# A change to a kernel

A Trainium2 kernel in Tile. Each change is traced through the code before it is run; then its result is given, and at the end why.

## The inputs

From the reference program:

~~~python
D_MODEL = 1024
BATCH = 1
SEQ = 512
DEPTH = 2
D_MIX = D_MODEL
CHUNK = 128
A_GROUPS = 4
A_WIDTH = D_MIX // 4
A_HEAD = A_WIDTH // A_GROUPS
B_GROUPS = 4
B_WIDTH = D_MIX // 4
CONV_W = 3
C_HEADS = 4
C_WIDTH = D_MIX // 2
C_HEAD = C_WIDTH // C_HEADS
ROPE_BASE = 10000.0
D_PROJ = 2 * A_WIDTH + 3 * B_WIDTH + 4 * C_WIDTH
D_FF = 2816
MACARON = 0.5
EPS = 1e-6
N_EVEN = (DEPTH + 1) // 2
N_ODD = DEPTH // 2
POOL_DIM = D_MODEL // 2
POOL_WINDOWS = (2, 4, 8, 16)
N_POOL_GROUPS = len(POOL_WINDOWS)
POOL_GROUP_DIM = POOL_DIM // N_POOL_GROUPS
MLA_HEADS = 8
QK_NOPE_DIM = 64
QK_ROPE_DIM = 32
QK_DIM = QK_NOPE_DIM + QK_ROPE_DIM
V_HEAD_DIM = 64
Q_LORA_RANK = 256
KV_LORA_RANK = 128
Q_BLOCK = 128
EVEN_IN_DIM = POOL_DIM + Q_LORA_RANK + KV_LORA_RANK + QK_ROPE_DIM
EVEN_MIX_DIM = POOL_DIM + MLA_HEADS * V_HEAD_DIM
LRU_WIDTH = D_MODEL
LRU_HEADS = 4
LRU_HEAD_DIM = LRU_WIDTH // LRU_HEADS
CONV_WIDTH = 4
LRU_C = 8.0
MEM_TOKENS = 256
MEM_HEADS = 4
RMS_EPS = 1e-6
def setup_inputs(seed=0):
    out = dict(first_inputs(seed))
    for name, value in second_inputs(seed + 1).items():
        if name != "x":
            out[name + "_2"] = value
    return out
def setup_inputs(seed=0):
    import zlib
    import numpy as np
    out = dict(_drawn_inputs(seed))
    spreads = {}
    factors = {'ev_norm_2': 4.138,
     'ev_pool_scale_2': 4.693,
     'ev_q_norm_2': 8.0,
     'ev_kv_norm_2': 8.0,
     'od_norm_2': 4.72,
     'od_b_rgate_2': 8.0,
     'od_b_igate_2': 8.0,
     'xa_norm_x_2': 8.0,
     'xa_norm_mem_2': 8.0,
     'ffn_norm_2': 3.138,
     'final_norm_2': 2.792}
    for name, (base, spread) in spreads.items():
        noise = np.random.default_rng([zlib.crc32(name.encode()), seed]).standard_normal(out[name].shape)
        drawn = base * np.exp(spread * noise) if base else spread * noise
        out[name] = __import__('jax').numpy.asarray(drawn.astype(out[name].dtype))
    for name, factor in factors.items():
        out[name] = (out[name] * factor).astype(out[name].dtype)
    return out
~~~

## The kernel

This version passes the check below. Parts that the changes do not touch are left out, as marked.

~~~python
import math
from contextlib import ExitStack
import numpy as np
import concourse.bass as bass
import concourse.tile as tile
from concourse import mybir
from concourse._compat import with_exitstack
F32 = mybir.dt.float32
F32R = mybir.dt.float32r
I32 = mybir.dt.int32
AF = mybir.ActivationFunctionType
ALU = mybir.AluOpType
AX = mybir.AxisListType
P = 128
S = 512
D = 1024
KC = D // P
NF = 22
PARTS = (range(0, 8), range(8, 15), range(15, 22))
M = 256
EPS = 1e-6
WINDOWS = (2, 4, 8, 16)
PAD = 16
_COLS = {}
_NCOL = 0
# ... lines 26 to 44 left out
def kernel_body(ctx: ExitStack, tc: tile.TileContext, A, out):
    nc = tc.nc
    V, SC, T, G = nc.vector, nc.scalar, nc.tensor, nc.gpsimd
    MUL, ADD, SUB, MAX, MIN = ALU.mult, ALU.add, ALU.subtract, ALU.max, ALU.min
    cp = ctx.enter_context(tc.tile_pool(name="cp", bufs=1))
    wp = ctx.enter_context(tc.tile_pool(name="wp", bufs=1))
    pp = ctx.enter_context(tc.tile_pool(name="pp", bufs=1))
    sp = ctx.enter_context(tc.tile_pool(name="sp", bufs=2))
    ps_p = ctx.enter_context(tc.tile_pool(name="ps_p", bufs=8, space=bass.MemoryType.PSUM))
    uid = [0]
    lab = ['i']
    def nm(s):
        uid[0] += 1
        return f"{s}_{lab[0]}_{uid[0]}"
    def page(tag, dt=F32, n=S):
        return pp.tile([P, n], dt, tag=tag, name=nm(tag))
    def scr(i, n=S):
        return sp.tile([P, n], F32, tag=f"s{i}", name=nm(f"s{i}"))
    def small(tag, n, bufs=2):
        return sp.tile([P, n], F32, tag=tag, name=nm(tag), bufs=bufs)
    def psum(n=S):
        return ps_p.tile([P, n], F32, tag="ps", name=nm("ps"))
    def const(name, n, dt=F32):
        t = cp.tile([P, n], dt, tag=name, name=name)
        nc.sync.dma_start(t, A[name])
        return t
    x = [cp.tile([P, S], F32, tag=f"x{k}", name=f"x{k}") for k in range(KC)]
    nc.sync.dma_start(x[0], A["x"][:, 0, :])
    cols = const("cols", _NCOL)
    ones = cp.tile([P, P], F32, tag="ones", name="ones")
    G.memset(ones, 1.0)
    late = {}
    def col(name, i=0):
        j = _COLS[name] + i
        return cols[:, j:j + 1]
    def load_late():
        for n, k in (("c_ident", P), ("c_neg", P), ("c_rope", 3), ("c_corr", 4 * PAD)):
            late[n] = const(n, k)
    def tt(o, a, b, op):
        V.tensor_tensor(o, a, b, op=op)
    def weight(src, n):
        raw = wp.tile([P, 1024], F32, tag="wr", name=nm("wr"), bufs=3)
        nc.sync.dma_start(raw[:, :n], src)
        hi = wp.tile([P, 1024], F32R, tag="wh", name=nm("wh"), bufs=5)
        lo = wp.tile([P, 1024], F32R, tag="wl", name=nm("wl"), bufs=5)
        SC.activation(hi[:, :n], raw[:, :n], AF.Copy)
        tt(lo[:, :n], raw[:, :n], hi[:, :n].bitcast(F32), SUB)
        return hi, lo
    def split(hi, lo, src):
        SC.activation(hi, src, AF.Copy)
        tt(lo, src, hi.bitcast(F32), SUB)
    def split_scaled(hi, lo, src, g):
        SC.activation(hi, src, AF.Identity, scale=g)
        V.scalar_tensor_tensor(lo, src, g, hi.bitcast(F32), op0=MUL, op1=SUB)
    def mm3(ps, a, b, start, stop):
        T.matmul(ps, lhsT=a[0], rhs=b[0], start=start, stop=False)
        T.matmul(ps, lhsT=a[0], rhs=b[1], start=False, stop=False)
        T.matmul(ps, lhsT=a[1], rhs=b[0], start=False, stop=stop)
    def mm(ps, a, b, start=True, stop=True):
        T.matmul(ps, lhsT=a, rhs=b, start=start, stop=stop)
    def chunk(w, k, n=P, base=0):
        return w[0][:, base + k * n:base + (k + 1) * n], w[1][:, base + k * n:base + (k + 1) * n]
    def project(srcs, rhs, kcs, n=S):
        ws = [weight(s, len(kcs) * P) for s in srcs]
        pss = [psum(n) for _ in srcs]
        for i, k in enumerate(kcs):
            for w, ps in zip(ws, pss):
                mm3(ps, chunk(w, k), rhs[k], i == 0, i == len(kcs) - 1)
        return pss
    def project_rows(src2, lhs, toks):
        pss = [psum(256) for _ in toks]
        for half in range(2):
            w = weight(src2[half], 1024)
            for t, ps in zip(toks, pss):
                for k4 in range(4):
                    k = half * 4 + k4
                    a = (lhs[k][0][:, t * P:(t + 1) * P], lhs[k][1][:, t * P:(t + 1) * P])
                    mm3(ps, a, chunk(w, k4, 256), k == 0, k == KC - 1)
        return pss
    def project_steps(src, rhs, kcs, step, done):
        w, ps = weight(src, len(kcs) * P), psum()
        for i, k in enumerate(kcs):
            mm3(ps, chunk(w, k), rhs[k], i == 0, i == len(kcs) - 1)
            if i == len(kcs) - 1:
                done(ps)
            elif i % step == step - 1:
                yield
    class Pipe:
        def __init__(self):
            self.live = []
        def round(self, unit=None):
            self.live = [u for u in self.live if next(u, self) is not self]
            if unit is not None and next(unit, self) is not self:
                self.live.append(unit)
        def flush(self):
            while self.live:
                self.round()
# ... lines 142 to 145 left out
        V.scalar_tensor_tensor(o, t1, 1.5, y0, op0=ADD, op1=MUL)
    class Norm:
        def __init__(self, dim, n=S):
            self.dim, self.n, self.acc = dim, n, None
        def add(self, src):
            if self.acc is None:
                self.acc = sp.tile([P, self.n], F32, tag="acc", name=nm("acc"), bufs=1)
                SC.activation(self.acc, src, AF.Square)
            else:
                sq = scr(0, self.n)
                SC.activation(sq, src, AF.Square)
                tt(self.acc, self.acc, sq, ADD)
        done = None
        def get(self):
            if self.done is None:
                self.done = self.finish()
            return self.done
        def finish(self, o=None):
            n = self.n
            ps = psum(n)
            mm(ps, ones, self.acc)
            v, y0, t0, t1 = scr(0, n), scr(1, n), scr(2, n), scr(3, n)
            V.tensor_scalar(v, ps, 1.0 / self.dim, EPS, op0=MUL, op1=ADD)
            if o is None:
                o = sp.tile([P, S], F32, tag="rstd", name=nm("rstd"), bufs=2)[:, :n]
            rsqrt_of(o, v, t0, t1, y0)
            return o
    def to_cols(r, n, tag="rcol"):
        ps = psum(n)
        for j in range(n):
            mm(ps[:, j:j + 1], r[:, j * P:(j + 1) * P], late["c_ident"][:, 0:1])
        o = small(tag, n)
        V.tensor_copy(o, ps)
        return o
    def xg_tile(k, part, dt=F32R, n=S):
        return pp.tile([P, n], dt, tag=f"X{k}{part}", name=nm("xg"))
    def a_tile(k):
        return (pp.tile([P, S], F32R, tag=f"A{k}h", name=nm("ah")),
                pp.tile([P, S], F32R, tag=f"A{k}l", name=nm("al")))
    class State:
        xg = None
        norm = None
    st = State()
    def norm_chunk(k, gname):
        if k == 0:
            st.norm = Norm(D)
            st.xg = [None] * KC
        if gname is not None:
            st.xg[k] = (xg_tile(k, "h"), xg_tile(k, "l"))
            split_scaled(st.xg[k][0], st.xg[k][1], x[k], col(gname, k))
        st.norm.add(x[k])
    def x_update(m, ps, coef, gname):
        V.scalar_tensor_tensor(x[m], ps, coef, x[m], op0=MUL, op1=ADD)
        norm_chunk(m, gname)
    def project_out(src, ys, kcs, gname):
        lab[0] = lab[0] + "O"
        for ms in ((0, 1), (2,), (3,), (4,), (5,), (6,), (7,)):
            for m, ps in zip(ms, project([src[m] for m in ms], ys, kcs)):
                x_update(m, ps, 1.0, gname)
        return st.norm
    def final_norm(gname, r):
        r = r.get()
        for k in range(KC):
            V.scalar_tensor_tensor(x[k], x[k], col(gname, k), r, op0=MUL, op1=MUL)
    def phase(n):
        lab[0] = n
    def ffn(rstd, w_gate, w_up, w_down, coef, gname, hook=None):
        base = lab[0]
        for pi, part in enumerate(PARTS):
            lab[0] = base + f"gu{pi}"
            if pi == 1 and hook is not None:
                hook()
            ys = []
            for i, f in enumerate(part):
                pg, pu = project([w_gate[f], w_up[f]], st.xg, range(KC))
                r = rstd.get()
                gs, sl, us, a = scr(0), scr(1), scr(2), scr(3)
                tt(gs, pg, r, MUL)
                SC.activation(sl, gs, AF.Silu)
                tt(us, pu, r, MUL)
                tt(a, us, sl, MUL)
                y = a_tile(i)
                split(y[0], y[1], a)
                ys.append(y)
            n = len(part)
            lab[0] = base + f"dn{pi}"
            for m in range(KC):
                ps, = project([w_down[m][:, part[0] * P:(part[-1] + 1) * P]], ys, range(n))
                if pi < len(PARTS) - 1:
                    V.scalar_tensor_tensor(x[m], ps, coef, x[m], op0=MUL, op1=ADD)
                else:
                    x_update(m, ps, coef, gname)
        return st.norm
    def first_mixer(l, rstd):
        w = A["w_in"][l]
        wv = A["w_in_v"][l]
        ys = [None] * KC
        vtok = [page(f"P{12 + j}") for j in range(4)]
        for half in range(2):
            pss = project_rows(wv[1 + half], st.xg, range(4))
            if half == 0:
                rstd = rstd.get()
                rcol = to_cols(rstd, 4)
                crs, srs = page("P0"), page("P1")
                for name, t in (("c_cos", crs), ("c_sin", srs)):
                    c = scr(0)
                    nc.sync.dma_start(c, A[name])
                    tt(t, c, rstd, MUL)
            for j in range(4):
                SC.activation(vtok[j][:, half * 256:(half + 1) * 256], pss[j], AF.Identity,
                              scale=rcol[:, j:j + 1])
        def rotated(ps, tag):
            a, b, o = scr(0), scr(1), page(tag)
            tt(a, ps, crs, MUL)
            tt(b[0:64], ps[64:128], srs[64:128], MUL)
            tt(b[64:128], ps[0:64], srs[0:64], MUL)
            tt(o, a, b, ADD)
            return o
        def retention(h):
            e = h % 2
            dec = page(f"P{16 + e}")
            nc.sync.dma_start(dec, A["c_dec"][h])
            pq, pk = project([w[10 + h], w[14 + h]], st.xg, range(KC))
            qT = rotated(pq, f"P{2 + 2 * e}")
            kT = rotated(pk, f"P{3 + 2 * e}")
            pg, = project([w[22 + h]], st.xg, range(KC))
            gs, sg = scr(0), page(f"P{6 + e}")
            tt(gs, pg, rstd, MUL)
            SC.activation(sg, gs, AF.Silu)
            yield
# ... lines 276 to 305 left out
        def gate_values():
            vg = [page("P18"), page("P19")]
            stats, mv = small("stats", 96), small("mv", 32)
            pss = project_rows(wv[0], st.xg, range(4))
            for j in range(4):
                v = vg[j // 2][:, (j % 2) * 256:(j % 2) * 256 + 256]
                SC.activation(v, pss[j], AF.Gelu_apprx_tanh, scale=rcol[:, j:j + 1])
                for g in range(4):
                    i = 4 * j + g
                    V.bn_stats(stats[:, 6 * i:6 * i + 6], v[:, g * 64:(g + 1) * 64])
                    V.bn_aggr(mv[:, 2 * i:2 * i + 2], stats[:, 6 * i:6 * i + 6])
            rs = inv_std(mv, 16)
            for j in range(4):
                v = vg[j // 2][:, (j % 2) * 256:(j % 2) * 256 + 256]
                for g in range(4):
                    i = 4 * j + g
                    V.tensor_scalar(v[:, g * 64:(g + 1) * 64], v[:, g * 64:(g + 1) * 64],
                                    mv[:, 2 * i:2 * i + 1], rs[:, i:i + 1], op0=SUB, op1=MUL)
            wsr, ws, bb, tri = page("P0"), page("P1"), page("P17"), scr(0, P)
            nc.sync.dma_start(wsr, A["ws"][l])
            nc.sync.dma_start(tri, A["c_tri"])
            nc.sync.dma_start(bb, A["bs"][l])
            for g in range(4):
                tt(ws[:, g * P:(g + 1) * P], wsr[:, g * P:(g + 1) * P], tri, MUL)
            gate.update(vg=vg, ws=ws, bb=bb)
            yield
        def gate_units(c):
            pu, = project([w[c]], st.xg, range(KC))
            gs, u = scr(0), page(f"P{2 + c}")
            tt(gs, pu, rstd, MUL)
            SC.activation(u, gs, AF.Gelu_apprx_tanh)
            yield
            vg, ws, bb = gate["vg"], gate["ws"], gate["bb"]
            sv = scr(1)
            for e in range(2):
                g = 2 * c + e
                ps = psum()
                for n in range(4):
                    mm(ps[:, n * P:(n + 1) * P],
                       vg[n // 2][:, (n % 2) * 256 + c * P:(n % 2) * 256 + (c + 1) * P],
                       ws[:, g * P:(g + 1) * P])
                r = slice(64 * e, 64 * e + 64)
                V.scalar_tensor_tensor(
                    sv[r].rearrange("p (n t) -> p n t", n=4),
                    ps[r].rearrange("p (n t) -> p n t", n=4),
                    col(f"vn{l}", c)[r],
                    bb[r, g * P:(g + 1) * P].unsqueeze(1).to_broadcast([64, 4, P]),
                    op0=MUL, op1=ADD)
            y = scr(2)
            tt(y, u, sv, MUL)
            ys[c] = a_tile(c)
            split(ys[c][0], ys[c][1], y)
        def short_conv(c):
            px, pc = project([w[8 + c], w[6 + c]], st.xg, range(KC))
            a, b = scr(0), scr(1)
            tt(a, px, rstd, MUL)
            tt(b, pc, rstd, MUL)
            z = padded("zp")
            tt(z[:, PAD:], a, b, MUL)
            y = scr(2)
            for i in range(3):
                src, wcol = z[:, PAD - 2 + i:PAD - 2 + i + S], col(f"conv{l}", 2 * i + c)
                if i == 0:
                    V.tensor_scalar(y, src, wcol, None, op0=MUL)
                else:
                    V.scalar_tensor_tensor(y, src, wcol, y, op0=MUL, op1=ADD)
            pb, = project([w[4 + c]], st.xg, range(KC))
            a, y2 = scr(0), scr(3)
            tt(a, pb, rstd, MUL)
            tt(y2, a, y, MUL)
            ys[2 + c] = a_tile(2 + c)
            split(ys[2 + c][0], ys[2 + c][1], y2)
            yield
        pipe = Pipe()
        for u in [retention(h) for h in range(4)] + [gate_values(), gate_units(0), gate_units(1),
                                                     short_conv(0), short_conv(1)]:
            pipe.round(u)
        pipe.flush()
        return project_out(A["w_out"][l], ys, (4, 5, 6, 7, 0, 1, 2, 3), f"ffn2{l}")
    def padded(tag):
        z = sp.tile([P, PAD + S], F32, tag=tag, name=nm(tag), bufs=2)
        G.memset(z[:, :PAD], 0.0)
        return z
    def inv_std(mv, n):
# ... lines 390 to 392 left out
        return o
    def mem_prep(l):
        raws, mg = [], []
        for i in range(2):
# ... lines 397 to 399 left out
        acc = page("P15")
# ... lines 401 to 414 left out
        ps = psum(M)
# ... lines 416 to 423 left out
    def mem_kv(l, mg, r):
        rcol = to_cols(r, 2, "mcol")
        kk = [page(f"P{12 + i}") for i in range(4)]
        K = [kk[c // 2][:, (c % 2) * M:(c % 2 + 1) * M] for c in range(KC)]
        vv = [[page(f"P{16 + 2 * i + j}") for j in range(2)] for i in range(2)]
        kv[l] = (K, vv)
        for c in range(KC):
            ps, = project([A["xa_k"][l][c]], mg, range(KC), M)
            tt(K[c], ps, r, MUL)
            yield
        for q in range(4):
            pss = project_rows(A["xa_v"][l][q], mg, range(2))
            for i in range(2):
                SC.activation(vv[i][q // 2][:, (q % 2) * 256:(q % 2 + 1) * 256], pss[i], AF.Identity,
                              scale=rcol[:, i:i + 1])
            yield
    kv = {}
    def softmax_rows(ps, e, scale):
        mx, nb, sm, rc = (small(t, 1, 4) for t in ("mx", "nb", "sm", "rc"))
        V.reduce_max(out=mx, in_=ps, axis=AX.X)
        V.tensor_scalar(nb, mx, -scale, None, op0=MUL)
        SC.activation(e, ps, AF.Exp, bias=nb, scale=scale, accum_out=sm)
        V.reciprocal(rc, sm)
        V.tensor_scalar(e, e, rc, None, op0=MUL)
    def cross(l, rstd, gname):
        K, vv = kv[l]
        q, ys = {}, [None] * KC
        def query(c):
            def done(ps):
                q[c] = page(f"P{c}")
                tt(q[c], ps, rstd.get(), MUL)
            yield from project_steps(A["xa_q"][l][c], st.xg, range(KC), 4, done)
        def queries():
            for c in range(KC):
                yield from query(c)
                yield
        def unit(h, t, pT):
            ps = psum(M)
            for d in range(2):
                mm(ps, q[2 * h + d][:, t * P:(t + 1) * P], K[2 * h + d], d == 0, d == 1)
            e = scr(t % 2, M)
            softmax_rows(ps, e, 1.0 / 16.0)
            yield
            yield
            pt = psum(M)
            for m in range(2):
                T.transpose(pt[:, m * P:(m + 1) * P], e[:, m * P:(m + 1) * P], late["c_ident"])
            SC.activation(
                pT.rearrange("p (m q) -> p m q", m=2)[:, :, t * P:(t + 1) * P],
                pt.rearrange("p (m q) -> p m q", m=2), AF.Copy)
            if t == 3:
                yield
                for d in range(2):
                    c = 2 * h + d
                    po = psum()
                    for m in range(2):
                        mm(po, vv[m][c // 4][:, (c % 4) * P:(c % 4 + 1) * P], pT[:, m * S:(m + 1) * S],
                           m == 0, m == 1)
                    ys[c] = a_tile(c)
                    split(ys[c][0], ys[c][1], po)
        qs = queries()
        for _ in range(5):
            next(qs, None)
        pipe = Pipe()
        for h in range(4):
            pT = page(f"B{h % 2}", n=1024)
            for t in range(4):
                pipe.round(unit(h, t, pT))
                next(qs, None)
        pipe.flush()
        return project_out(A["xa_o"][l], ys, range(KC), gname)
    def even_mixer(rstd, gname):
        w = A["ev_w_in"]
        pcq = project([w[4], w[5]], st.xg, range(KC))
        rstd = rstd.get()
        pos, ang, k0, k1 = scr(0), scr(1), scr(2), scr(3)
        posi = sp.tile([P, S], I32, tag="acc", name=nm("posi"), bufs=1)
        nc.sync.dma_start(posi, A["pos"])
        V.tensor_copy(pos, posi)
        V.tensor_scalar(ang, pos, late["c_rope"][:, 0:1], None, op0=MUL)
        V.tensor_scalar(k0, ang, 1.0 / (2.0 * math.pi), late["c_rope"][:, 1:2], op0=MUL, op1=ADD)
        big = 1.5 * 2.0 ** 23
        V.tensor_scalar(k1, k0, big, big, op0=ADD, op1=SUB)
        rem = 2.0 * math.pi
        for bits in (7, 7, 7, None):
            c = rem if bits is None else math.floor(rem * 2.0 ** (bits - 1 - math.floor(math.log2(rem)))) \
                / 2.0 ** (bits - 1 - math.floor(math.log2(rem)))
            rem -= c
            V.scalar_tensor_tensor(ang, k1, -c, ang, op0=MUL, op1=ADD)
        V.tensor_scalar(ang, ang, late["c_rope"][:, 2:3], 3.1415925, op0=ADD, op1=MIN)
        V.tensor_scalar(ang, ang, -3.1415925, None, op0=MAX)
        tab = page("P2")
        SC.activation(tab, ang, AF.Sin)
        nq = Norm(256)
        cq = []
        for c in range(2):
            t = scr(1)
            tt(t, pcq[c], rstd, MUL)
            pair = (page(f"P{5 + 2 * c}", F32R), page("P6" if c == 0 else "P0", F32R))
            split_scaled(pair[0], pair[1], t, col("qn", c))
            nq.add(t)
            cq.append(pair)
        pkv, pkr0 = project([w[6], w[7]], st.xg, range(KC))
        rq = nq.finish(page("P4"))
        qtab = page("P3")
        tt(qtab, tab, rq, MUL)
        t = scr(1)
        tt(t, pkv, rstd, MUL)
        ckb = page("B0", F32R, 1024)
        ck = (ckb[:, 0:S], ckb[:, S:2 * S])
        split_scaled(ck[0], ck[1], t, col("kvn"))
        nkv = Norm(128)
        nkv.add(t)
        ktab, kt = scr(1), scr(2)
        tt(ktab, tab, rstd, MUL)
        tt(kt, pkr0, ktab, MUL)
        ys = [None] * KC
        pw = page("B1", n=1024)
        nc.sync.dma_start(pw[:, :512], A["pool_w"])
        def pool(g, ps):
            win = WINDOWS[g]
            z = padded("zp")
            tt(z[:, PAD:], ps, rstd, MUL)
            cur, lo, step = z, 0, 1
            while step < win:
                nxt = sp.tile([P, PAD + S], F32, tag="zq", name=nm("zq"), bufs=2)
                lo += step
                tt(nxt[:, lo:], cur[:, lo:], cur[:, lo - step:PAD + S - step], ADD)
                cur, step = nxt, 2 * step
            tt(cur[:, PAD:2 * PAD], cur[:, PAD:2 * PAD], late["c_corr"][:, g * PAD:(g + 1) * PAD], MUL)
            pooled = xg_tile(5 + g // 2, "hl"[g % 2], F32)
            V.scalar_tensor_tensor(pooled, cur[:, PAD:], 1.0 / win, z[:, PAD:], op0=MUL, op1=SUB)
            return pooled
        def pool_out(g, pooled):
            ps = psum()
            mm(ps, pw[:, g * P:(g + 1) * P], pooled)
            ys[g] = a_tile(g)
            split_scaled(ys[g][0], ys[g][1], ps, col("ps", g))
        pu = project([w[0], w[1]], st.xg, range(KC))
        rkv = nkv.finish(page("P1"))
        pkr, dup = psum(), scr(3, P)
        nc.sync.dma_start(dup, A["c_dup"])
        mm(pkr, dup, kt)
        pu += project([w[2], w[3]], st.xg, range(KC))
        rkc = to_cols(rkv, 4)
        kh = [xg_tile(i // 2 * 3, "hl"[i % 2], F32) for i in range(4)]
        for t in kh:
            SC.activation(t[64:128], pkr[64:128], AF.Copy)
        vt = [xg_tile(1 + j // 2, "hl"[j % 2], F32) for j in range(4)]
        wv = weight(A["kv_v"], 512)
        for j in range(4):
            ps = psum()
            mm3(ps, (ck[0][:, j * P:(j + 1) * P], ck[1][:, j * P:(j + 1) * P]),
                (wv[0][:, :512], wv[1][:, :512]), True, True)
            SC.activation(vt[j], ps, AF.Identity, scale=rkc[:, j:j + 1])
        wk = weight(A["kv_k"], 512)
        scale = 96.0 ** -0.5
        qh, po, wqs = {}, {}, {}
        def prepare(h):
            pr, e = divmod(h, 2)
            if e == 0:
                pk = psum()
                mm3(pk, chunk(wk, pr), ck, True, True)
                a = 2 * (pr % 2)
                tt(kh[a][0:64], pk[0:64], rkv[0:64], MUL)
                tt(kh[a + 1][0:64], pk[64:128], rkv[64:128], MUL)
                wqs[pr] = weight(A["q_up"][pr], 512)
            pq = psum()
            for c in range(2):
                mm3(pq, chunk(wqs[pr], 2 * e + c), cq[c], c == 0, c == 1)
            qh[h] = xg_tile(4, "hl"[e], F32)
            tt(qh[h], pq, qtab, MUL)
        def unit(h, t):
            pr, e = divmod(h, 2)
            n = (t + 1) * P
            ps = psum(n)
            mm(ps, qh[h][:, t * P:n], kh[h % 4][:, :n])
            tt(ps[:, t * P:n], ps[:, t * P:n], late["c_neg"], ADD)
            ex = scr(t % 2, n)
            softmax_rows(ps, ex, scale)
            yield
            yield
            pt = psum(n)
            for j in range(t + 1):
                T.transpose(pt[:, j * P:(j + 1) * P], ex[:, j * P:(j + 1) * P], late["c_ident"])
            pts = scr(2 + t % 2, n)
            SC.activation(pts, pt, AF.Copy)
            yield
            if e == 0 and t == 0:
                po[pr] = psum()
            for j in range(t + 1):
                mm(po[pr][64 * e:64 * e + 64, t * P:n], vt[j][:, h * 64:(h + 1) * 64],
                   pts[:, j * P:(j + 1) * P], j == 0, j == t)
            if e == 1 and t == 3:
                ys[4 + pr] = a_tile(4 + pr)
                split(ys[4 + pr][0], ys[4 + pr][1], po[pr])
        prepare(0)
        pooled = [pool(g, pu[g]) for g in range(2)]
        prepare(1)
        pooled += [pool(g, pu[g]) for g in range(2, 4)]
        pipe = Pipe()
        for h in range(8):
            for t in range(4):
                pipe.round(unit(h, t))
                if t == 1 and 1 <= h < 7:
                    prepare(h + 1)
                if h == 0:
                    pool_out(t, pooled[t])
        pipe.flush()
        return project_out(A["ev_w_out"], ys, range(KC), gname)
    def odd_mixer(rstd, gname):
        w = A["od_w_in"]
        posi = sp.tile([P, S], I32, tag="acc", name=nm("posi"), bufs=1)
        nc.sync.dma_start(posi, A["pos"])
        pos, reset = scr(0), page("P16")
        V.tensor_copy(pos, posi)
        V.tensor_scalar(reset, pos, 0.0, 1e33, op0=ALU.is_equal, op1=MUL)
# ... lines 641 to 644 left out
        SC.activation(e, a, AF.Exp, scale=-1.0)
        V.tensor_scalar(a, e, 2.0, None, op0=ADD)
# ... lines 647 to 655 left out
        V.scalar_tensor_tensor(s8, s8, 2.0, a, op0=MUL, op1=ADD)
        V.tensor_scalar(c8, s8, -8.0, -1e-30, op0=MUL, op1=MIN)
        V.tensor_scalar(c8n, c8, -1.0, None, op0=MUL)
        xt = [page(f"P{i}") for i in (4, 5, 6, 7, 12, 13, 14, 15)]
        ys = [None] * KC
        def branch(h):
            cs = (2 * h, 2 * h + 1)
            for c, ps in zip(cs, project([w[8 + c] for c in cs], st.xg, range(KC))):
                z = padded("zp")
                tt(z[:, PAD:], ps, rstd.get(), MUL)
                for i in range(4):
                    src = z[:, PAD - 3 + i:PAD - 3 + i + S]
                    wcol = col("oconv", 8 * i + c)
                    if i == 0:
                        SC.activation(xt[c], src, AF.Identity, scale=wcol, bias=col("ocb", c))
                    else:
                        V.scalar_tensor_tensor(xt[c], src, wcol, xt[c], op0=MUL, op1=ADD)
                ys[c] = a_tile(c)
                split(ys[c][0], ys[c][1], xt[c])
            yield
            wg = weight(A["od_gates"][h], 1024)
            ri = []
            for gate in range(2):
                for m in range(2):
                    ps = psum()
                    for k in range(2):
                        mm3(ps, chunk(wg, 4 * gate + 2 * m + k), ys[2 * h + k], k == 0, k == 1)
                    t = page(f"P{2 * gate + m}")
                    SC.activation(t, ps, AF.Sigmoid, bias=col("obi" if gate else "obr", 2 * h + m))
                    ri.append(t)
            for m in range(2):
                c = 2 * h + m
                r, i = ri[m], ri[2 + m]
                tt(r, r, reset, ADD)
                a, th, a2, m2 = scr(0), scr(1), scr(2), scr(3)
                SC.activation(a, r, AF.Exp, scale=c8[:, c:c + 1])
                SC.activation(th, r, AF.Tanh, scale=c8n[:, c:c + 1])
                SC.activation(a2, a, AF.Square)
                SC.activation(a2, a2, AF.Identity, bias=1.0)
                V.scalar_tensor_tensor(m2, th, 0.0, a2, op0=MAX, op1=MUL)
                SC.activation(m2, m2, AF.Sqrt)
                tt(i, i, xt[c], MUL)
                tt(i, i, m2, MUL)
                V.tensor_tensor_scan(xt[c], a, i, 0.0, op0=MUL, op1=ADD)
        def gated(c):
            ps, = project([w[c]], st.xg, range(KC))
            gs, ge, y = scr(0), scr(1), scr(2)
            tt(gs, ps, rstd.get(), MUL)
            SC.activation(ge, gs, AF.Gelu_apprx_tanh)
            tt(y, ge, xt[c], MUL)
            ys[c] = a_tile(c)
            split(ys[c][0], ys[c][1], y)
        pipe = Pipe()
        for h in range(4):
            pipe.round(branch(h))
        ps4 = gated(0)
        pipe.flush()
        for c in range(1, KC):
            gated(c)
        m = mem_prep(1)
        return project_out(A["od_w_out"], ys, range(KC), gname), m
    norm_chunk(0, "ffn10")
    for k in range(1, KC):
        nc.sync.dma_start(x[k], A["x"][:, k, :])
        norm_chunk(k, "ffn10")
    r = st.norm
    mem = []
    for l in range(2):
        phase(f"f1{l}")
# ... lines 725 to 727 left out
        r = first_mixer(l, r)
        phase(f"f2{l}")
        r = ffn(r, A["f2_gate"][l], A["f2_up"][l], A["f2_down"][l], 0.5, "ffn11" if l == 0 else None,
                (lambda: mem.append(mem_prep(0))) if l == 1 else None)
    phase("kv0")
    steps = mem_kv(0, *mem[0])
    for _ in range(2):
        next(steps)
    final_norm("final", r)
    for k in range(KC):
        norm_chunk(k, "ev")
    for _ in steps:
        pass
    r = st.norm
    for l in range(2):
        if l == 0:
            phase("ev")
            r = even_mixer(r, "xax0")
        else:
            phase("od")
            r, m = odd_mixer(r, "xax1")
            phase("kv1")
            for i, _ in enumerate(mem_kv(1, *m)):
                if i == 0:
                    r.get()
        phase(f"xa{l}")
        r = cross(l, r, f"ffn{l}")
        phase(f"g{l}")
        r = ffn(r, A["g_gate"][l], A["g_up"][l], A["g_down"][l], 1.0, "od" if l == 0 else None)
    final_norm("final2", r)
    for k in range(KC):
        nc.sync.dma_start(out[:, k, :], x[k])
def _fm(w):
    k, m = w.shape
    return np.ascontiguousarray(w.reshape(k // P, P, m // P, P).transpose(2, 1, 0, 3)).reshape(m // P, P, k)
# ... lines 763 to 766 left out
def _pc(v):
    return v.reshape(-1, P).T
def _rows(v, n=P):
    return np.ascontiguousarray(np.broadcast_to(v.reshape(1, -1), (n, v.size)))
def _constants():
# ... lines 772 to 775 left out
    dup = np.zeros((P, P), np.float32)
# ... lines 777 to 783 left out
    rope[64:, 0] = np.tile(inv, 4)
# ... lines 785 to 794 left out
    half = 64
# ... lines 796 to 810 left out
    def put(name, v):
        v = _pc(v)
        cols[:, _COLS[name]:_COLS[name] + v.shape[1]] = v
# ... lines 814 to 836 left out
    def each(f, w):
        return np.stack([f(v) for v in w])
# ... lines 839 to 875 left out
def kernel(**inputs):
# ... lines 877 to 881 left out
    for name, a in arrays.items():
        feed[f"in_{name}_dram"] = a
        aps[name] = nc.dram_tensor(f"in_{name}_dram", a.shape, mybir.dt.from_np(a.dtype), kind="ExternalInput").ap()
    out = nc.dram_tensor("out_0_dram", (P, KC, S), F32, kind="ExternalOutput").ap()
# ... lines 886 to 891 left out
~~~

## The check

Each version is built for the chip and then run in the instruction-level simulator with its race detector on. The run must end, and the outputs must be finite and agree with the reference within bounds. A version can fail by a data race, a semaphore race, a deadlock, NaN or inf, wrong values, a read of memory that it has not written, or a refusal by the build. The simulator fills memory that was never written with NaN and refuses most reads of bytes that still belong to an earlier tile. Tile gives a tile its slot at its first write; tiles of one tag take their slots in the order in which the code first writes them, while other ready work may be reordered; a deadlock over slots is found when the kernel is built. The race detector takes semaphore waits and drains, with what follows from them, as order. Queue order serves between TensorE's matmuls and transposes, except in the row-tile case below; on another engine it does not order a compute instruction's write after an earlier compute instruction's read, whatever the distance. It also counts as data races, when nothing orders them, two engines on one PSUM bank and 32-partition quadrant, reads included; two matmuls from different row tiles of one tiling mode into one bank and quadrant; and two Pool instructions in which different Q7 cores both read or both write the same 16 partitions, the cores being counted from each operand's start partition. A wait on an engine's compute instruction covers its earlier compute instructions. Most reads of SBUF or PSUM bytes last written under another tensor's name are refused, padding included.

## Change 1, to the kernel above

~~~diff
--- before.py
+++ after.py
@@ -7,6 +7,7 @@
 from concourse._compat import with_exitstack
 F32 = mybir.dt.float32
 F32R = mybir.dt.float32r
+BF16 = mybir.dt.bfloat16
 I32 = mybir.dt.int32
 AF = mybir.ActivationFunctionType
 ALU = mybir.AluOpType
@@ -78,8 +79,13 @@
         j = _COLS[name] + i
         return cols[:, j:j + 1]
     def load_late():
-        for n, k in (("c_ident", P), ("c_neg", P), ("c_rope", 3), ("c_corr", 4 * PAD)):
+        for n, k in (("c_ident", P), ("c_rope", 3), ("c_corr", 4 * PAD)):
             late[n] = const(n, k)
+        neg = scr(0, P)
+        nc.sync.dma_start(neg, A["c_neg"])
+        for n, src in (("ident16", late["c_ident"]), ("neg16", neg)):
+            late[n] = cp.tile([P, P], BF16, tag=n, name=n)
+            V.tensor_copy(late[n], src)
     def tt(o, a, b, op):
         V.tensor_tensor(o, a, b, op=op)
     def weight(src, n):
@@ -104,8 +110,9 @@
         T.matmul(ps, lhsT=a, rhs=b, start=start, stop=stop)
     def chunk(w, k, n=P, base=0):
         return w[0][:, base + k * n:base + (k + 1) * n], w[1][:, base + k * n:base + (k + 1) * n]
+    early = []
     def project(srcs, rhs, kcs, n=S):
-        ws = [weight(s, len(kcs) * P) for s in srcs]
+        ws = [early.pop(0) if early else weight(s, len(kcs) * P) for s in srcs]
         pss = [psum(n) for _ in srcs]
         for i, k in enumerate(kcs):
             for w, ps in zip(ws, pss):
@@ -154,8 +161,12 @@
             else:
                 sq = scr(0, self.n)
                 SC.activation(sq, src, AF.Square)
-                tt(self.acc, self.acc, sq, ADD)
+                if self.pool:
+                    G.tensor_tensor(self.acc, sq, self.acc, op=ADD)
+                else:
+                    tt(self.acc, self.acc, sq, ADD)
         done = None
+        pool = False
         def get(self):
             if self.done is None:
                 self.done = self.finish()
@@ -186,9 +197,10 @@
         xg = None
         norm = None
     st = State()
-    def norm_chunk(k, gname):
+    def norm_chunk(k, gname, pool=False):
         if k == 0:
             st.norm = Norm(D)
+            st.norm.pool = pool
             st.xg = [None] * KC
         if gname is not None:
             st.xg[k] = (xg_tile(k, "h"), xg_tile(k, "l"))
@@ -197,16 +209,27 @@
     def x_update(m, ps, coef, gname):
         V.scalar_tensor_tensor(x[m], ps, coef, x[m], op0=MUL, op1=ADD)
         norm_chunk(m, gname)
-    def project_out(src, ys, kcs, gname):
+    def pair_steps(srcs, ys, kcs):
+        ws, pss = [weight(s, KC * P) for s in srcs], [psum() for _ in srcs]
+        for i, k in enumerate(kcs):
+            for w, ps in zip(ws, pss):
+                mm3(ps, chunk(w, k), ys[k], i == 0, i == len(kcs) - 1)
+            yield pss
+    def project_out(src, ys, kcs, gname, first=None, hook=None):
         lab[0] = lab[0] + "O"
-        for ms in ((0, 1), (2,), (3,), (4,), (5,), (6,), (7,)):
-            for m, ps in zip(ms, project([src[m] for m in ms], ys, kcs)):
-                x_update(m, ps, 1.0, gname)
+        first = first or pair_steps(src[:2], ys, kcs)
+        for pss in first:
+            pass
+        for m, ps in enumerate(pss):
+            x_update(m, ps, 1.0, gname)
+        if hook is not None:
+            hook()
+        for m in range(2, KC):
+            ps, = project([src[m]], ys, kcs)
+            x_update(m, ps, 1.0, gname)
         return st.norm
-    def final_norm(gname, r):
-        r = r.get()
-        for k in range(KC):
-            V.scalar_tensor_tensor(x[k], x[k], col(gname, k), r, op0=MUL, op1=MUL)
+    def final_norm(gname, r, k):
+        V.scalar_tensor_tensor(x[k], x[k], col(gname, k), r.get(), op0=MUL, op1=MUL)
     def phase(n):
         lab[0] = n
     def ffn(rstd, w_gate, w_up, w_down, coef, gname, hook=None):
@@ -241,19 +264,20 @@
         wv = A["w_in_v"][l]
         ys = [None] * KC
         vtok = [page(f"P{12 + j}") for j in range(4)]
-        for half in range(2):
-            pss = project_rows(wv[1 + half], st.xg, range(4))
-            if half == 0:
-                rstd = rstd.get()
-                rcol = to_cols(rstd, 4)
-                crs, srs = page("P0"), page("P1")
-                for name, t in (("c_cos", crs), ("c_sin", srs)):
-                    c = scr(0)
-                    nc.sync.dma_start(c, A[name])
-                    tt(t, c, rstd, MUL)
+        pss = project_rows(wv[1], st.xg, range(4))
+        rstd = rstd.get()
+        first_qk = project([w[10], w[14]], st.xg, range(KC))
+        rcol = to_cols(rstd, 4)
+        crs, srs = page("P0"), page("P1")
+        for name, t in (("c_cos", crs), ("c_sin", srs)):
+            c = scr(0)
+            nc.sync.dma_start(c, A[name])
+            tt(t, c, rstd, MUL)
+        def values(half, pss):
             for j in range(4):
                 SC.activation(vtok[j][:, half * 256:(half + 1) * 256], pss[j], AF.Identity,
                               scale=rcol[:, j:j + 1])
+        values(0, pss)
         def rotated(ps, tag):
             a, b, o = scr(0), scr(1), page(tag)
             tt(a, ps, crs, MUL)
@@ -265,7 +289,7 @@
             e = h % 2
             dec = page(f"P{16 + e}")
             nc.sync.dma_start(dec, A["c_dec"][h])
-            pq, pk = project([w[10 + h], w[14 + h]], st.xg, range(KC))
+            pq, pk = first_qk if h == 0 else project([w[10 + h], w[14 + h]], st.xg, range(KC))
             qT = rotated(pq, f"P{2 + 2 * e}")
             kT = rotated(pk, f"P{3 + 2 * e}")
             pg, = project([w[22 + h]], st.xg, range(KC))
@@ -321,7 +345,8 @@
                     i = 4 * j + g
                     V.tensor_scalar(v[:, g * 64:(g + 1) * 64], v[:, g * 64:(g + 1) * 64],
                                     mv[:, 2 * i:2 * i + 1], rs[:, i:i + 1], op0=SUB, op1=MUL)
-            wsr, ws, bb, tri = page("P0"), page("P1"), page("P17"), scr(0, P)
+            wsr, ws, bb = (pp.tile([P, S], F32, tag=t, name=nm("ws")) for t in ("A2h", "A2l", "A3h"))
+            tri = scr(0, P)
             nc.sync.dma_start(wsr, A["ws"][l])
             nc.sync.dma_start(tri, A["c_tri"])
             nc.sync.dma_start(bb, A["bs"][l])
@@ -377,8 +402,10 @@
             split(ys[2 + c][0], ys[2 + c][1], y2)
             yield
         pipe = Pipe()
-        for u in [retention(h) for h in range(4)] + [gate_values(), gate_units(0), gate_units(1),
-                                                     short_conv(0), short_conv(1)]:
+        pipe.round(retention(0))
+        values(1, project_rows(wv[2], st.xg, range(4)))
+        for u in (retention(1), gate_values(), retention(2), retention(3),
+                  gate_units(0), gate_units(1), short_conv(0), short_conv(1)):
             pipe.round(u)
         pipe.flush()
         return project_out(A["w_out"][l], ys, (4, 5, 6, 7, 0, 1, 2, 3), f"ffn2{l}")
@@ -438,11 +465,10 @@
                               scale=rcol[:, i:i + 1])
             yield
     kv = {}
-    def softmax_rows(ps, e, scale):
-        mx, nb, sm, rc = (small(t, 1, 4) for t in ("mx", "nb", "sm", "rc"))
-        V.reduce_max(out=mx, in_=ps, axis=AX.X)
-        V.tensor_scalar(nb, mx, -scale, None, op0=MUL)
-        SC.activation(e, ps, AF.Exp, bias=nb, scale=scale, accum_out=sm)
+    def softmax_rows(ps, e):
+        nb, sm, rc = (small(t, 1, 4) for t in ("nb", "sm", "rc"))
+        V.reduce_max(out=nb, in_=ps, axis=AX.X, negate=True)
+        SC.activation(e, ps, AF.Exp, bias=nb, accum_out=sm)
         V.reciprocal(rc, sm)
         V.tensor_scalar(e, e, rc, None, op0=MUL)
     def cross(l, rstd, gname):
@@ -451,7 +477,7 @@
         def query(c):
             def done(ps):
                 q[c] = page(f"P{c}")
-                tt(q[c], ps, rstd.get(), MUL)
+                V.scalar_tensor_tensor(q[c], ps, 1.0 / 16.0, rstd.get(), op0=MUL, op1=MUL)
             yield from project_steps(A["xa_q"][l][c], st.xg, range(KC), 4, done)
         def queries():
             for c in range(KC):
@@ -462,7 +488,7 @@
             for d in range(2):
                 mm(ps, q[2 * h + d][:, t * P:(t + 1) * P], K[2 * h + d], d == 0, d == 1)
             e = scr(t % 2, M)
-            softmax_rows(ps, e, 1.0 / 16.0)
+            softmax_rows(ps, e)
             yield
             yield
             pt = psum(M)
@@ -490,14 +516,15 @@
             for t in range(4):
                 pipe.round(unit(h, t, pT))
                 next(qs, None)
-        pipe.flush()
-        return project_out(A["xa_o"][l], ys, range(KC), gname)
-    def even_mixer(rstd, gname):
-        w = A["ev_w_in"]
-        pcq = project([w[4], w[5]], st.xg, range(KC))
-        rstd = rstd.get()
+        first = pair_steps(A["xa_o"][l][:2], ys, range(KC))
+        for _ in range(3):
+            next(first)
+            next(first)
+            pipe.round()
+        return project_out(A["xa_o"][l], ys, range(KC), gname, first)
+    def rotary_table():
         pos, ang, k0, k1 = scr(0), scr(1), scr(2), scr(3)
-        posi = sp.tile([P, S], I32, tag="acc", name=nm("posi"), bufs=1)
+        posi = sp.tile([P, S], I32, tag="zq", name=nm("posi"), bufs=2)
         nc.sync.dma_start(posi, A["pos"])
         V.tensor_copy(pos, posi)
         V.tensor_scalar(ang, pos, late["c_rope"][:, 0:1], None, op0=MUL)
@@ -512,8 +539,13 @@
             V.scalar_tensor_tensor(ang, k1, -c, ang, op0=MUL, op1=ADD)
         V.tensor_scalar(ang, ang, late["c_rope"][:, 2:3], 3.1415925, op0=ADD, op1=MIN)
         V.tensor_scalar(ang, ang, -3.1415925, None, op0=MAX)
-        tab = page("P2")
+        tab = sp.tile([P, PAD + S], F32, tag="zp", name=nm("tab"), bufs=2)[:, :S]
         SC.activation(tab, ang, AF.Sin)
+        return tab
+    def even_mixer(rstd, tab, gname):
+        w = A["ev_w_in"]
+        pcq = project([w[4], w[5]], st.xg, range(KC))
+        rstd = rstd.get()
         nq = Norm(256)
         cq = []
         for c in range(2):
@@ -524,9 +556,6 @@
             nq.add(t)
             cq.append(pair)
         pkv, pkr0 = project([w[6], w[7]], st.xg, range(KC))
-        rq = nq.finish(page("P4"))
-        qtab = page("P3")
-        tt(qtab, tab, rq, MUL)
         t = scr(1)
         tt(t, pkv, rstd, MUL)
         ckb = page("B0", F32R, 1024)
@@ -540,31 +569,34 @@
         ys = [None] * KC
         pw = page("B1", n=1024)
         nc.sync.dma_start(pw[:, :512], A["pool_w"])
-        def pool(g, ps):
-            win = WINDOWS[g]
-            z = padded("zp")
-            tt(z[:, PAD:], ps, rstd, MUL)
-            cur, lo, step = z, 0, 1
-            while step < win:
-                nxt = sp.tile([P, PAD + S], F32, tag="zq", name=nm("zq"), bufs=2)
-                lo += step
-                tt(nxt[:, lo:], cur[:, lo:], cur[:, lo - step:PAD + S - step], ADD)
+        nc.sync.dma_start(pw[:, 512:512 + P], A["c_dup"])
+        def pool_in(g, ps):
+            u = xg_tile(5 + g // 2, "hl"[g % 2], F32)
+            tt(u, ps, rstd, MUL)
+            return u
+        def pool(g, u):
+            cur, step = u, 1
+            while step < WINDOWS[g]:
+                nxt = sp.tile([P, S], F32, tag="zq", name=nm("zq"), bufs=2)
+                G.tensor_copy(nxt[:, :step], cur[:, :step])
+                G.tensor_tensor(nxt[:, step:], cur[:, step:], cur[:, :S - step], op=ADD)
                 cur, step = nxt, 2 * step
-            tt(cur[:, PAD:2 * PAD], cur[:, PAD:2 * PAD], late["c_corr"][:, g * PAD:(g + 1) * PAD], MUL)
-            pooled = xg_tile(5 + g // 2, "hl"[g % 2], F32)
-            V.scalar_tensor_tensor(pooled, cur[:, PAD:], 1.0 / win, z[:, PAD:], op0=MUL, op1=SUB)
-            return pooled
+            G.tensor_tensor(cur[:, :PAD], cur[:, :PAD], late["c_corr"][:, g * PAD:(g + 1) * PAD], op=MUL)
+            V.scalar_tensor_tensor(u, cur, 1.0 / WINDOWS[g], u, op0=MUL, op1=SUB)
         def pool_out(g, pooled):
             ps = psum()
             mm(ps, pw[:, g * P:(g + 1) * P], pooled)
             ys[g] = a_tile(g)
             split_scaled(ys[g][0], ys[g][1], ps, col("ps", g))
         pu = project([w[0], w[1]], st.xg, range(KC))
+        rq = nq.finish(page("P4"))
+        qtab = page("P3")
+        V.scalar_tensor_tensor(qtab, tab, 96.0 ** -0.5, rq, op0=MUL, op1=MUL)
         rkv = nkv.finish(page("P1"))
-        pkr, dup = psum(), scr(3, P)
-        nc.sync.dma_start(dup, A["c_dup"])
-        mm(pkr, dup, kt)
         pu += project([w[2], w[3]], st.xg, range(KC))
+        pu = [pool_in(g, ps) for g, ps in enumerate(pu)]
+        pkr = psum()
+        mm(pkr, pw[:, 512:512 + P], kt)
         rkc = to_cols(rkv, 4)
         kh = [xg_tile(i // 2 * 3, "hl"[i % 2], F32) for i in range(4)]
         for t in kh:
@@ -577,7 +609,6 @@
                 (wv[0][:, :512], wv[1][:, :512]), True, True)
             SC.activation(vt[j], ps, AF.Identity, scale=rkc[:, j:j + 1])
         wk = weight(A["kv_k"], 512)
-        scale = 96.0 ** -0.5
         qh, po, wqs = {}, {}, {}
         def prepare(h):
             pr, e = divmod(h, 2)
@@ -597,10 +628,11 @@
             pr, e = divmod(h, 2)
             n = (t + 1) * P
             ps = psum(n)
-            mm(ps, qh[h][:, t * P:n], kh[h % 4][:, :n])
-            tt(ps[:, t * P:n], ps[:, t * P:n], late["c_neg"], ADD)
+            mm(ps, qh[h][:, t * P:n], kh[h % 4][:, :n], True, False)
+            mm(ps[:, t * P:n], late["ident16"], late["neg16"], False, True)
             ex = scr(t % 2, n)
-            softmax_rows(ps, ex, scale)
+            softmax_rows(ps, ex)
+            yield
             yield
             yield
             pt = psum(n)
@@ -609,28 +641,33 @@
             pts = scr(2 + t % 2, n)
             SC.activation(pts, pt, AF.Copy)
             yield
-            if e == 0 and t == 0:
+            if pr not in po:
                 po[pr] = psum()
             for j in range(t + 1):
                 mm(po[pr][64 * e:64 * e + 64, t * P:n], vt[j][:, h * 64:(h + 1) * 64],
                    pts[:, j * P:(j + 1) * P], j == 0, j == t)
-            if e == 1 and t == 3:
+            if e == 1 and t == 1:
                 ys[4 + pr] = a_tile(4 + pr)
                 split(ys[4 + pr][0], ys[4 + pr][1], po[pr])
         prepare(0)
-        pooled = [pool(g, pu[g]) for g in range(2)]
         prepare(1)
-        pooled += [pool(g, pu[g]) for g in range(2, 4)]
         pipe = Pipe()
         for h in range(8):
-            for t in range(4):
+            for i, t in enumerate((3, 0, 2, 1)):
                 pipe.round(unit(h, t))
-                if t == 1 and 1 <= h < 7:
+                if i == 1 and 1 <= h < 7:
                     prepare(h + 1)
-                if h == 0:
-                    pool_out(t, pooled[t])
+                if i == 2 and 1 <= h < 5:
+                    pool(h - 1, pu[h - 1])
+                if i == 3 and 2 <= h < 6:
+                    pool_out(h - 2, pu[h - 2])
+        first = pair_steps(A["ev_w_out"][:2], ys, range(KC))
+        for _ in range(3):
+            next(first)
+            next(first)
+            pipe.round()
         pipe.flush()
-        return project_out(A["ev_w_out"], ys, range(KC), gname)
+        return project_out(A["ev_w_out"], ys, range(KC), gname, first)
     def odd_mixer(rstd, gname):
         w = A["od_w_in"]
         posi = sp.tile([P, S], I32, tag="acc", name=nm("posi"), bufs=1)
@@ -667,11 +704,12 @@
                     src = z[:, PAD - 3 + i:PAD - 3 + i + S]
                     wcol = col("oconv", 8 * i + c)
                     if i == 0:
-                        SC.activation(xt[c], src, AF.Identity, scale=wcol, bias=col("ocb", c))
+                        V.tensor_scalar(xt[c], src, wcol, col("ocb", c), op0=MUL, op1=ADD)
                     else:
                         V.scalar_tensor_tensor(xt[c], src, wcol, xt[c], op0=MUL, op1=ADD)
                 ys[c] = a_tile(c)
                 split(ys[c][0], ys[c][1], xt[c])
+            yield
             yield
             wg = weight(A["od_gates"][h], 1024)
             ri = []
@@ -683,41 +721,43 @@
                     t = page(f"P{2 * gate + m}")
                     SC.activation(t, ps, AF.Sigmoid, bias=col("obi" if gate else "obr", 2 * h + m))
                     ri.append(t)
+            ge = page(f"B{h % 2}", n=1024)
+            for m, ps in enumerate(project([w[c] for c in cs], st.xg, range(KC))):
+                gs = scr(0)
+                tt(gs, ps, rstd.get(), MUL)
+                SC.activation(ge[:, m * S:(m + 1) * S], gs, AF.Gelu_apprx_tanh)
             for m in range(2):
                 c = 2 * h + m
                 r, i = ri[m], ri[2 + m]
-                tt(r, r, reset, ADD)
+                G.tensor_tensor(r, r, reset, op=ADD)
+                G.tensor_tensor(i, i, xt[c], op=MUL)
                 a, th, a2, m2 = scr(0), scr(1), scr(2), scr(3)
                 SC.activation(a, r, AF.Exp, scale=c8[:, c:c + 1])
                 SC.activation(th, r, AF.Tanh, scale=c8n[:, c:c + 1])
                 SC.activation(a2, a, AF.Square)
-                SC.activation(a2, a2, AF.Identity, bias=1.0)
-                V.scalar_tensor_tensor(m2, th, 0.0, a2, op0=MAX, op1=MUL)
+                V.scalar_tensor_tensor(m2, a2, 1.0, th, op0=ADD, op1=MUL)
+                V.tensor_scalar(m2, m2, 0.0, None, op0=MAX)
                 SC.activation(m2, m2, AF.Sqrt)
-                tt(i, i, xt[c], MUL)
                 tt(i, i, m2, MUL)
                 V.tensor_tensor_scan(xt[c], a, i, 0.0, op0=MUL, op1=ADD)
-        def gated(c):
-            ps, = project([w[c]], st.xg, range(KC))
-            gs, ge, y = scr(0), scr(1), scr(2)
-            tt(gs, ps, rstd.get(), MUL)
-            SC.activation(ge, gs, AF.Gelu_apprx_tanh)
-            tt(y, ge, xt[c], MUL)
-            ys[c] = a_tile(c)
-            split(ys[c][0], ys[c][1], y)
+                tt(i, ge[:, m * S:(m + 1) * S], xt[c], MUL)
+                ys[c] = a_tile(c)
+                split(ys[c][0], ys[c][1], i)
         pipe = Pipe()
         for h in range(4):
             pipe.round(branch(h))
-        ps4 = gated(0)
-        pipe.flush()
-        for c in range(1, KC):
-            gated(c)
-        m = mem_prep(1)
-        return project_out(A["od_w_out"], ys, range(KC), gname), m
-    norm_chunk(0, "ffn10")
+        first = pair_steps(A["od_w_out"][:2], ys, range(KC))
+        while pipe.live:
+            pipe.round()
+        m = []
+        return project_out(A["od_w_out"], ys, range(KC), gname, first, lambda: m.append(mem_prep(1))), m
+    early += [weight(A["f1_gate"][0][0], 1024)]
     for k in range(1, KC):
         nc.sync.dma_start(x[k], A["x"][:, k, :])
-        norm_chunk(k, "ffn10")
+        if k == 1:
+            early += [weight(A["f1_up"][0][0], 1024)]
+        norm_chunk(k - 1, "ffn10")
+    norm_chunk(KC - 1, "ffn10")
     r = st.norm
     mem = []
     for l in range(2):
@@ -728,34 +768,35 @@
         r = first_mixer(l, r)
         phase(f"f2{l}")
         r = ffn(r, A["f2_gate"][l], A["f2_up"][l], A["f2_down"][l], 0.5, "ffn11" if l == 0 else None,
-                (lambda: mem.append(mem_prep(0))) if l == 1 else None)
+                (lambda: mem.append((mem_prep(0), rotary_table()))) if l == 1 else None)
     phase("kv0")
-    steps = mem_kv(0, *mem[0])
+    steps = mem_kv(0, *mem[0][0])
     for _ in range(2):
         next(steps)
-    final_norm("final", r)
     for k in range(KC):
-        norm_chunk(k, "ev")
+        final_norm("final", r, k)
+        norm_chunk(k, "ev", True)
+        next(steps)
     for _ in steps:
         pass
     r = st.norm
     for l in range(2):
         if l == 0:
             phase("ev")
-            r = even_mixer(r, "xax0")
+            r = even_mixer(r, mem[0][1], "xax0")
         else:
             phase("od")
             r, m = odd_mixer(r, "xax1")
             phase("kv1")
-            for i, _ in enumerate(mem_kv(1, *m)):
+            for i, _ in enumerate(mem_kv(1, *m[0])):
                 if i == 0:
                     r.get()
         phase(f"xa{l}")
         r = cross(l, r, f"ffn{l}")
         phase(f"g{l}")
         r = ffn(r, A["g_gate"][l], A["g_up"][l], A["g_down"][l], 1.0, "od" if l == 0 else None)
-    final_norm("final2", r)
     for k in range(KC):
+        final_norm("final2", r, k)
         nc.sync.dma_start(out[:, k, :], x[k])
 def _fm(w):
     k, m = w.shape
~~~

### Trace

1. The diff, in order.
- `load_late`: `c_neg` becomes a staging `scr(0, P)`; bf16 `ident16` and `neg16` are added in `cp`.
- `early`: two weights are loaded ahead and popped by `project`.
- `Norm.pool`: the square sum may run on Pool.
- `pair_steps`, `project_out`: the first two output columns become a generator. `final_norm` goes per chunk.
- `first_mixer`: `first_qk`, `values`, a new unit order, and `wsr, ws, bb` on tags A2h, A2l, A3h.
- `softmax_rows`: negated maximum, no scale; the scale moves into `q` and `qtab`.
- `cross`, `even_mixer`: drains interleaved with `pair_steps`; `rotary_table` moved (tags zq, zp); the pooling sums go to Pool; `nq.finish` is later; one more yield; t order 3,0,2,1.
- `odd_mixer`: gate folded into `branch`, `ge` on B0/B1, `mem_prep(1)` as a hook.
- Driver: shifted `norm_chunk`, interleaved `mem_kv` steps.

2. Space. `c_neg` frees 512 bytes per partition; the two bf16 [P,128] tiles take 256 each. `mx` is gone and zq shrinks from 528 to 512 columns. No other tag grows, since `tab` fits zp and `ge` fits B's 1024.

3. `early`. Does the first `project` call take the right pair? The list is `f1_gate[0][0]`, `f1_up[0][0]`, and `ffn` calls `project([w_gate[f], w_up[f]])`. The call in the f1 phase is in an omitted line, but the weights' names match. Two of five wh/wl slots are held, so nothing starves. Chunks: k=1 normalises 0, k=7 normalises 6, then `KC - 1`; each of the eight is done once.

4. Pool square sum. `G.tensor_tensor(self.acc, sq, self.acc, op=ADD)` has only SBUF operands, all starting at partition 0 over 128, so each core stays in its own 16 partitions. `final_norm("final", r, 0)` calls `r.get()`, which reads the old acc before `norm_chunk(0)` writes the new one in the single acc slot. `mem_kv` yields 8+4=12 times; 2+8 are taken and the final loop takes the rest, so no StopIteration.

5. `first_mixer`. PSUM: four row tiles, a finish tile released after its read, two for `first_qk`, one for `to_cols`: eight at most, and `values(0, pss)` frees four. Is `vtok`'s second half read before `values(1, ...)`? `pipe.round(retention(0))` runs only to the first yield, whose printed lines do not touch `vtok`.
`wsr, ws, bb`: `short_conv(0)` claims A2h/A2l by `a_tile(2)`. The pipe advances live units first, so the second half of `gate_units(1)`, the last reader of `ws` and `bb`, precedes it in code. P0, P1 and P17 stay with the retention heads, which now run after `gate_values`; the new tags serve that. Retention's later stages are left out, so its use of P18/P19 and scratch cannot be checked.

6. Cross drain. Unit(3,3) starts in round 15 and sets `ys[6], ys[7]` in round 18. Before rounds 16, 17, 18 the generator consumes k=0,1; 2,3; 4,5. Unit(2,3), started in round 11, set `ys[4], ys[5]` in round 14. k=6,7 are consumed in `project_out`, after round 18. Unit(3,3) is then finished, so the dropped flush loses nothing.

7. Even drain. A unit now does scores at R, transposes at R+3, output at R+4. Unit(7,1) is R=31 and ends in round 35, inside `flush`. k=4,5 come before round 34: pr=1 is finished in round 19. `ys[7]` is set in round 35, before `project_out` uses it. With order 3,0,2,1, the guard `e == 1 and t == 1` marks the last unit of a pair, and `if pr not in po` allocates at the first. Each output group runs to its stop before another starts in that bank.
Scratch: `ex` tags run s1,s0,s0,s1,s1,s0,s0,s1. Three are live after a start; no three in a row share one tag, against two slots. `qh` slot e is rewritten in round 4h+1 for head h+1, after the scores of head h-1, last in round 4h-1.

8. `nq.finish` after `nkv.add`. Both accumulators use tag acc with one slot: is this a slot deadlock? The ScalarE Square into `nkv.acc` must await `mm(ps, ones, nq.acc)`, later in the code. That matmul needs only `nq.acc` and a PSUM slot after pcq, pkv, pkr0 and two pu tiles, whose weight splits are ready ScalarE work that may be scheduled ahead. The blocked Square holds its `t` in s1; `ktab` takes the other s1 slot, frees it after `kt`, and `y0` gets it. `kt` holds one s2 slot and the finish uses the other. No edge leads from `nq`'s matmul back to the Square, so no cycle forms.

9. Masked scores. `mm(ps, qh.., True, False)` sets the bits over n columns; the bf16 matmul with start False then adds `neg` on the last 128, as the Trainium skill's PSUM page says for set bits. Identity transposed times `neg` gives `neg`. Could 0 times the mask be NaN? Only if `c_neg` is infinite or overflows bf16; `_constants` is left out. `qtab` carries 96^-0.5 once over all rows, and `q` 1/16 once. `nb` is the negated maximum; whether `reduce_max` takes `negate` is not printed.

10. Pooling. `nxt[:, :step]` copies and the remainder adds, equal to the zero-padded sum. Window 16 ping-pongs between two zq slots, each released before reuse. The smallest window is 2, so `cur` is never `u` when corrected. `pool_in` writes X5/X6 after the last `st.xg` projection. `pool` at h=1..4 precedes `pool_out` at h=2..5. All Pool operands are SBUF. `c_dup` is loaded into `pw[:, 512:640]` before its matmul.

11. `tab` sits in zp from the ffn hook through `ktab` and `qtab`; no `padded` call is printed between them, and only its S written columns are read.

12. Odd. `max((a2+1)*th, 0)` equals the old product since a2+1 is positive. Each `a_tile(c)` is reclaimed after its gate matmuls in the same branch. `while pipe.live` finishes every branch before `first` starts. `m` is filled by the hook before `m[0]` is read; `mem_prep`'s tags are partly unseen.

13. Weighing. No printed line gives a fault. The riskiest new access is `nkv.acc` claiming the acc slot before `nq.finish`; it closes because `mm(ps, ones, self.acc)` depends on nothing behind that claim. Remaining doubt lies in the unseen retention lines, the mask value and `negate`. The forecast is a pass.

Verdict before the run: it passes the check (chance of passing: 73 in 100).

### Result

The version passed the check.

## Why change 1 passed

A near version was refused by the build:

~~~text
ValueError: I-13570: Engine Pool is invalid for TensorScalarPtr instruction. Must be DVE. A scalar_tensor_tensor runs only on the Vector engine (DVE), and the compiler refuses the program. Use nc.vector.scalar_tensor_tensor
  line 928, in kernel: kernel_body(tc, aps, out)
  line 778, in kernel_body: norm_chunk(k, "ev", True)
  line 208, in norm_chunk: st.norm.add(x[k])
  line 165, in add: G.scalar_tensor_tensor(self.acc, sq, 1.0, self.acc, op0=MUL, op1=ADD)
~~~

From that version to this one:

~~~diff
--- before.py
+++ after.py
@@ -163,5 +163,5 @@
                 SC.activation(sq, src, AF.Square)
                 if self.pool:
-                    G.scalar_tensor_tensor(self.acc, sq, 1.0, self.acc, op0=MUL, op1=ADD)
+                    G.tensor_tensor(self.acc, sq, self.acc, op=ADD)
                 else:
                     tt(self.acc, self.acc, sq, ADD)
@@ -580,8 +580,8 @@
                 nxt = sp.tile([P, S], F32, tag="zq", name=nm("zq"), bufs=2)
                 G.tensor_copy(nxt[:, :step], cur[:, :step])
-                G.scalar_tensor_tensor(nxt[:, step:], cur[:, step:], 1.0, cur[:, :S - step], op0=MUL, op1=ADD)
+                G.tensor_tensor(nxt[:, step:], cur[:, step:], cur[:, :S - step], op=ADD)
                 cur, step = nxt, 2 * step
             G.tensor_tensor(cur[:, :PAD], cur[:, :PAD], late["c_corr"][:, g * PAD:(g + 1) * PAD], op=MUL)
-            G.scalar_tensor_tensor(u, cur, 1.0 / WINDOWS[g], u, op0=MUL, op1=SUB)
+            V.scalar_tensor_tensor(u, cur, 1.0 / WINDOWS[g], u, op0=MUL, op1=SUB)
         def pool_out(g, pooled):
             ps = psum()
@@ -730,11 +730,11 @@
                 c = 2 * h + m
                 r, i = ri[m], ri[2 + m]
-                G.scalar_tensor_tensor(r, r, 1.0, reset, op0=MUL, op1=ADD)
-                G.scalar_tensor_tensor(i, i, 1.0, xt[c], op0=MUL, op1=MUL)
+                G.tensor_tensor(r, r, reset, op=ADD)
+                G.tensor_tensor(i, i, xt[c], op=MUL)
                 a, th, a2, m2 = scr(0), scr(1), scr(2), scr(3)
                 SC.activation(a, r, AF.Exp, scale=c8[:, c:c + 1])
                 SC.activation(th, r, AF.Tanh, scale=c8n[:, c:c + 1])
                 SC.activation(a2, a, AF.Square)
-                G.scalar_tensor_tensor(m2, a2, 1.0, th, op0=ADD, op1=MUL)
+                V.scalar_tensor_tensor(m2, a2, 1.0, th, op0=ADD, op1=MUL)
                 V.tensor_scalar(m2, m2, 0.0, None, op0=MAX)
                 SC.activation(m2, m2, AF.Sqrt)
~~~

The change moves one norm's square sums, the pooling steps before the final subtraction, and one gate sum and one gate product to Pool, and that is where it could most easily have broken: each moved form must be one that Pool executes. The line that keeps it right is `G.tensor_tensor(self.acc, sq, self.acc, op=ADD)`, a plain two-input add. `G.tensor_tensor` and `G.tensor_copy` in `pool` and `branch` follow the same rule.

The near version wrote `G.scalar_tensor_tensor(self.acc, sq, 1.0, self.acc, op0=MUL, op1=ADD)` there. The build refused it: "A scalar_tensor_tensor runs only on the Vector engine (DVE)". That rule comes from the message. The Trainium skill's GPSIMD page describes `TENSOR_TENSOR` and `tensor_copy` on that engine, which fits the accepted forms.

The message names only the line in `add`. The other Pool uses, in `pool` and `branch`, would likely be refused alike (not run separately). Two needed a scalar or a second operation, so they went to the Vector engine: `V.scalar_tensor_tensor(u, cur, 1.0 / WINDOWS[g], u, op0=MUL, op1=SUB)` and `V.scalar_tensor_tensor(m2, a2, 1.0, th, op0=ADD, op1=MUL)`. The rest only multiplied by 1.0 and lose nothing as `tensor_tensor`.

On a chip. No chip run of this version is shown, and a pass in the simulator leaves that open.

The trace in hindsight. The forecast was right. Steps 6 to 8 carried it: the round counts (18, 19, 35) and the acc-slot order recount correctly. But steps 4 and 10 tested Pool operands for memory and partitions only; neither asked whether the instruction itself is legal on Pool, which is what the near version broke.

Step 5 is false in "the retention heads, which now run after `gate_values`": the order is `retention(0)`, `retention(1)`, `gate_values()`, then `retention(2)` and `retention(3)`, so two of four heads start before it.

Step 3's first call, step 5's later retention stages, step 9's mask value and `negate`, and step 12's `mem_prep` rested on left-out lines or unprinted signatures. The pass settles these for the check.

To carry over. When elementwise work moves from the Vector engine to Pool, check that the instruction form itself exists there, not only that its operands lie in SBUF: here `tensor_tensor` and `tensor_copy` were accepted and `scalar_tensor_tensor` was refused.
